# A change to a kernel

A Trainium2 kernel in raw Bass. Each change is traced through the code before it is run; then its result is given, and at the end why.

## The inputs

From the reference program:

~~~python
D_MODEL = 1024
BATCH = 1
SEQ = 512
DEPTH = 2
N_A_LAYERS = DEPTH // 2
N_B_LAYERS = DEPTH - N_A_LAYERS
PLE_DIM = 256
NORM_EPS = 1e-6
DN_HEADS = 8
DN_DK = 128
DN_DV = 128
DN_CONV = 4
DN_CHUNK = 64
DN_QK = DN_HEADS * DN_DK
DN_V = DN_HEADS * DN_DV
DN_IN = 2 * DN_QK + 2 * DN_V + 2 * DN_HEADS
DIL_CONFIGS = ((128, 1), (512, 4), (2048, 16))
N_ATT_GROUPS = len(DIL_CONFIGS)
HEAD_DIM = 128
Q_PER_GROUP = 4
KV_PER_GROUP = 2
Q_REP = Q_PER_GROUP // KV_PER_GROUP
ATT_BLOCK = 128
ALIBI_MAX = 8.0
Q_WIDTH = N_ATT_GROUPS * Q_PER_GROUP * HEAD_DIM
KV_WIDTH = N_ATT_GROUPS * 2 * KV_PER_GROUP * HEAD_DIM
ATT_OUT = Q_PER_GROUP * HEAD_DIM
MOE_GROUPS = 4
MOE_EXPERTS_PER_GROUP = 8
MOE_EXPERTS = MOE_GROUPS * MOE_EXPERTS_PER_GROUP
MOE_TOPK = 2
MOE_HIDDEN = 512
MOE_BLOCK = 128
kernel_name = 'yoco_deltanet_dilated_hmoe'
~~~

The reference program's inputs, by name, type and shape:

~~~text
x: float32 [1, 512, 1024]
p: float32 [2, 1, 512, 256]
a_norm: float32 [1, 1024]
a_w_in: float32 [1, 1024, 4112]
a_conv: float32 [1, 4, 3072]
a_A_log: float32 [1, 8]
a_dt_bias: float32 [1, 8]
a_o_norm: float32 [1, 128]
a_w_out: float32 [1, 1024, 1024]
kv_norm: float32 [1024]
w_kv: float32 [1024, 1536]
k_norm: float32 [3, 128]
b_norm: float32 [1, 1024]
b_w_q: float32 [1, 1024, 1536]
b_q_norm: float32 [1, 3, 128]
b_w_out: float32 [1, 512, 1024]
ffn_norm: float32 [2, 1024]
w_router_group: float32 [2, 1024, 4]
b_router_group: float32 [2, 4]
w_router_expert: float32 [2, 1024, 32]
b_router_expert: float32 [2, 32]
w1: float32 [2, 32, 1024, 512]
w3: float32 [2, 32, 1024, 512]
w2: float32 [2, 32, 512, 1024]
ple_norm: float32 [2, 1024]
w_ple_gate: float32 [2, 1024, 1024]
w_ple_proj: float32 [2, 256, 1024]
~~~

## The kernel

This version passes the check below. Parts that the changes do not touch are left out, as marked.

~~~python
from contextlib import ExitStack
import concourse.bass as bass
from concourse import mybir
import numpy as np
F32 = mybir.dt.float32
BF16 = mybir.dt.bfloat16
F32R = mybir.dt.float32r
I32 = mybir.dt.int32
ACT = mybir.ActivationFunctionType
ALU = mybir.AluOpType
AX = mybir.AxisListType
P = 128
D = 1024
SEQ = 512
NT = SEQ // P
DC = D // P
HALF = 512
EPS = 1e-6
PLE = 256
HEADS, DK = 8, 128
# ... lines 21 to 96 left out
def prefetch_experts(sp, k, layer, slots=range(RING)):
# ... lines 98 to 128 left out
def store_rows(sp, k, layer, tiles, settled):
    for t in tiles:
        sp.wait_ge(*settled[t])
        sp.dma_start(k.rows[layer][t * P:(t + 1) * P, :], k.H[:, t, :]).then_inc(k.s_rows, 16)
# ... lines 133 to 138 left out
def gate(k, layer, half):
# ... lines 140 to 146 left out
def norm_semaphores(k, tag):
    s = Net()
    (s.ss, s.var, s.std, s.rstd, s.turned, s.xnT, s.xnT_odd) = (
        k.sem(f"{tag}_{name}") for name in ("ss", "var", "std", "rstd", "turned", "xnT", "xnT_odd"))
# ... lines 151 to 155 left out
def norm_chunk(pe, s, c):
    pe.wait_ge(s.xnT_odd if c % 2 else s.xnT, c // 2 + 1)
def norm_scalar(act, k, s, gain, fresh=True, meanwhile=None, banks=DC):
# ... lines 159 to 162 left out
    for c in range(1, DC, 2):
        act.wait_ge(s.turned, c + 1)
        act.activation(k.xnT[:, c, :], k.bank[c % banks][:, :], ACT.Copy, scale=gain[:, c:c + 1]).then_inc(s.xnT_odd, 1)
def norm_scalar_rows(act, k, s, arrived=None, tiles=range(0, NT, 2)):
    for t in tiles:
        if arrived:
            act.wait_ge(*arrived[t])
        act.activation(k.xn[:, t, :], k.H[:, t, :], ACT.Square, accum_out=k.ss[:, t:t + 1]).then_inc(s.ss, 1)
    act.wait_ge(s.var, 1)
    act.activation(k.std[:, :], k.var[:, :], ACT.Sqrt).then_inc(s.std, 1)
    act.wait_ge(s.rstd, 1)
    for t in range(1, NT, 2):
        act.activation(k.xn[:, t, :], k.H[:, t, :], ACT.Copy, scale=k.rstd[:, t:t + 1]).then_inc(s.xn_odd, 1)
def load_sqrt_table(act, k):
    act.activation(k.scrap[:, :], k.eps, ACT.Sqrt)
def norm_vector(dve, k, s, gain, fresh=True, banks=DC):
    if fresh:
        norm_vector_rows(dve, k, s)
    for c in range(0, DC, 2):
        dve.wait_ge(s.turned, c + 1)
        dve.tensor_scalar(k.xnT[:, c, :], k.bank[c % banks][:, :], gain[:, c:c + 1], None,
                          ALU.mult).then_inc(s.xnT, 1)
def norm_vector_rows(dve, k, s, arrived=None, tiles=range(1, NT, 2)):
# ... lines 186 to 192 left out
    dve.tensor_scalar(k.var[:, :], k.ss[:, :], 1.0 / D, EPS, ALU.mult, ALU.add).then_inc(s.var, 1)
    dve.wait_ge(s.std, 1)
    dve.reciprocal(k.rstd[:, :], k.std[:, :]).then_inc(s.rstd, 1)
    dve.wait_ge(s.rstd, 1)
    for t in range(0, NT, 2):
        dve.tensor_scalar(k.xn[:, t, :], k.H[:, t, :], k.rstd[:, t:t + 1], None, ALU.mult).then_inc(s.xn, 1)
def squares_scalar(act, k, s, t, out):
    act.activation(out, k.H[:, t, :], ACT.Square, accum_out=k.ss[:, t:t + 1]).then_inc(s.ss, 1)
# ... lines 201 to 203 left out
def variance(dve, k, s, by_scalar, by_vector):
    dve.wait_ge(s.ss_odd, by_vector)
    dve.wait_ge(s.ss, by_scalar)
    dve.tensor_scalar(k.var[:, :], k.ss[:, :], 1.0 / D, EPS, ALU.mult, ALU.add).then_inc(s.var, 1)
# ... lines 208 to 210 left out
def inverse_deviation(dve, k, s):
    dve.wait_ge(s.std, 1)
    dve.reciprocal(k.rstd[:, :], k.std[:, :]).then_inc(s.rstd, 1)
def raw_chunk_scalar(act, k, s, c, gain, banks):
    act.wait_ge(s.turned, c + 1)
    act.activation(k.xnT[:, c, :], k.bank[c % banks][:, :], ACT.Copy, scale=gain[:, c:c + 1]).then_inc(s.xnT_odd, 1)
def raw_chunk_vector(dve, k, s, c, gain, banks):
    dve.wait_ge(s.turned, c + 1)
    dve.tensor_scalar(k.xnT[:, c, :], k.bank[c % banks][:, :], gain[:, c:c + 1], None, ALU.mult).then_inc(s.xnT, 1)
# ... lines 220 to 259 left out
def raw_chunk(act, k, g, n):
    act.wait_ge(g.turned, n + 1)
    c = TURNED[n]
    act.activation(undivided(k, c), k.bank[c][:, :], ACT.Copy, scale=k.g_a[:, c:c + 1]).then_inc(g.raw, 1)
def input_scalar(act, k, g):
    for t in range(0, NT, 2):
        act.wait_ge(*g.x[t])
        act.activation(input_squares(k, t), k.H[:, t, :], ACT.Square, accum_out=k.ss[:, t:t + 1]).then_inc(g.ss, 1)
# ... lines 268 to 274 left out
def input_vector(dve, k, g):
# ... lines 276 to 281 left out
    dve.tensor_scalar(k.var[:, :], k.ss[:, :], 1.0 / D, EPS, ALU.mult, ALU.add).then_inc(g.var, 1)
    dve.wait_ge(g.std, 1)
    dve.reciprocal(k.rstd[:, :], k.std[:, :]).then_inc(g.rstd, 1)
    dve.wait_ge(g.rstd, 1)
    dve.wait_ge(g.ident, 16)
    for t in range(NT):
        dve.tensor_scalar(diagonal(k)[:, t, :], k.ident, k.rstd[:, t:t + 1], None, ALU.mult).then_inc(g.diag, 1)
# ... lines 289 to 291 left out
    for c in range(DC):
        dve.wait_ge(g.raw, TURNED.index(c) + 1)
        dve.tensor_tensor(k.xnT[:, c, :], undivided(k, c), deviations_row(k), ALU.mult).then_inc(g.xnT, 1)
# ... lines 295 to 306 left out
        last = pe.matmul(k.bank[ROW_CHUNK][:, t * P:(t + 1) * P], k.ones, diagonal(k)[:, t, :], start=True, stop=True)
    last.then_inc(g.spread, 1)
def input_chunk(pe, g, c):
    pe.wait_ge(g.xnT, c + 1)
# ... lines 311 to 318 left out
        last = pe.matmul(k.bank[2 + j][part_of(j), :], k.w_ab[:, c, :], k.xnT[:, c, :], start=(c < PARTS),
                         stop=(c >= DC - PARTS), skip_group_check=True)
# ... lines 321 to 326 left out
        last = pe.matmul(k.bank[2][:, t * 2 * HEADS:(t + 1) * 2 * HEADS], k.by_gate[:, t * P:(t + 1) * P], k.folded[:, :],
                         start=True, stop=True)
    last.then_inc(g.ab, 1)
def gates_pool(pool, k, g):
# ... lines 331 to 333 left out
    for j in range(1, PARTS):
        if j > 1:
            pool.wait_ge(g.folds, j - 1)
        pool.tensor_tensor(k.folded[:, :], first, k.ident[:, part_of(j)], ALU.add).then_inc(g.folds, 1)
# ... lines 338 to 343 left out
def gates_scalar(act, k, g):
# ... lines 345 to 356 left out
    act.activation(k.beta[:, :, :], ab[:, :, 0:HEADS], ACT.Exp, scale=-1.0).then_inc(g.eb, 1)
    act.activation(k.sp[:, :, :], k.sp[:, :, :], ACT.Exp, scale=-1.0).then_inc(g.es, 1)
# ... lines 359 to 428 left out
def invert_blocks(pool, k, s, g):
    part = slice(64 * g, 64 * (g + 1))
    L = k.Lb[part, :].rearrange("p (i j) -> p i j", i=BLOCK)
    T = k.Tb[part, :].rearrange("p (i j) -> p i j", i=BLOCK)
# ... lines 433 to 436 left out
    for j in range(BLOCK - 1):
        below = BLOCK - 1 - j
        step = k.step[part, 0:below * (j + 1)].rearrange("p (i c) -> p i c", i=below)
# ... lines 440 to 447 left out
def delta(k, loads, following):
# ... lines 449 to 452 left out
    bank = k.bank
# ... lines 454 to 459 left out
    def joined(a, l, t=None):
        a = a[:, 0:NT * P // 2] if t is None else a[:, t * P // 2:(t + 1) * P // 2]
        return a.rearrange("p (n b) -> p n b", b=1 << l)
    low, high = slice(0, P // 2), slice(P // 2, P)
    sides = ((slice(0, P), slice(0, P)), (low, high))
    with nc_block(k) as block:
        @block.tensor
        def _(pe):
            def queries_keys(h):
# ... lines 469 to 471 left out
                for j in range(2):
                    if h:
                        pe.wait_ge(s.conv, 2 * h - 1 + j)
                    for c in range(DC):
                        m = pe.matmul(bank[j][:, :], w[:, c, j, :], k.xnT[:, c, :], start=(c == 0), stop=(c == DC - 1))
# ... lines 477 to 479 left out
            def first_queries():
                w = load_half_head(k, 0, 0)[0].rearrange("p (c j n) -> p c j n", c=DC, j=2)
                pe.wait_ge(g.first_half, 16)
                for n, c in enumerate(TURNED):
# ... lines 484 to 490 left out
            def first_keys():
                w = load_half_head(k, 0, 0)[0].rearrange("p (c j n) -> p c j n", c=DC, j=2)
                for c in range(DC):
                    m = pe.matmul(bank[1][:, :], w[:, c, 1, :], k.xnT[:, c, :], start=(c == 0), stop=(c == DC - 1))
# ... lines 495 to 497 left out
            def values_gates(h):
                pe.wait_ge(s.vz_landed[h % 2], 16 * (h // 2 + 1))
                w = load_half_head(k, h, 1)[0].rearrange("p (c j n) -> p c j n", c=DC, j=2)
                for j in range(2):
# ... lines 502 to 505 left out
                    for c in range(DC):
                        m = pe.matmul(bank[j][:, :], w[:, c, j, :], k.xnT[:, c, :], start=(c == 0), stop=(c == DC - 1))
# ... lines 508 to 510 left out
            def unit(u, chunks):
                n, t = u // NT, u % NT
                for c in chunks:
                    w = k.w_out_late[c] if n else R.flat(0)[:, c * HALF:(c + 1) * HALF]
# ... lines 515 to 668 left out
        def _(dve):
            def conv(x, out, at, arrived, stepped, finished, taps=range(CONV)):
                which, h = at
                tap = lambda n: k.conv_w[:, which, h * CONV + n:h * CONV + n + 1]
                for n in taps:
# ... lines 674 to 678 left out
                    ins = dve.scalar_tensor_tensor(out[:, n:], x[:, 0:SEQ - n], tap(CONV - 1 - n), out[:, n:],
                                                   ALU.mult, ALU.add)
# ... lines 681 to 756 left out
            def remainder(h, t):
                dve.wait_ge(s.tok, 2 * h + 2)
                dve.wait_ge(s.kS, 3 * h + t)
                dve.scalar_tensor_tensor(k.vb[:, t, :], tile(bank[2], t), head_of(k.beG, h)[:, t:t + 1], k.vb[:, t, :],
                                         ALU.mult, ALU.add).then_inc(s.r, 1)
            def recur(h):
# ... lines 763 to 783 left out
                for t in range(NT - 1):
# ... lines 785 to 788 left out
                    else:
                        dve.wait_ge(s.St, 3 * h + t)
                        dve.scalar_tensor_tensor(new, old, head_of(k.eGlast, h)[:, t:t + 1], tile(bank[4], t),
                                                 ALU.mult, ALU.add).then_inc(s.St, 1)
# ... lines 793 to 819 left out
            for u in range(2 * NT):
                dve.wait_ge(done, u + 1)
                out = k.H[:, u % NT, u // NT * HALF:(u // NT + 1) * HALF]
                dve.tensor_tensor(out, out, bank[OUT_BANKS[u]][:, :], ALU.add).then_inc(added, 1)
        @block.scalar
        def _(act):
# ... lines 826 to 846 left out
            def keys(h):
# ... lines 848 to 850 left out
                for j in range(2):
                    act.wait_ge(s.ln, 2 * h + j + 1)
                    act.activation(k.rnorm[:, j, :], k.rnorm[:, j, :], ACT.Exp, scale=-0.5).then_inc(s.rn, 1)
                act.wait_ge(s.clip, 2 * h + 1)
                act.activation(k.L[:, h, :, :], k.L[:, h, :, :], ACT.Exp, scale=-1.0).then_inc(s.dec, 1)
# ... lines 856 to 866 left out
            def root(h):
                act.wait_ge(s.oss, h + 1)
                act.activation(k.rnorm[:, 2, :], bank[2][:, :], ACT.Ln, bias=k.eps[:, 0:1],
                               scale=1.0 / DK).then_inc(s.ln_o, 1)
                act.wait_ge(s.ln_o, h + 1)
                act.activation(k.rnorm[:, 2, :], k.rnorm[:, 2, :], ACT.Exp, scale=-0.5).then_inc(s.rn_o, 1)
# ... lines 873 to 904 left out
        def _(sp):
# ... lines 906 to 918 left out
            def export(h):
                sp.wait_ge(s.L, h + 1)
                out = k.L_blocks[h // GROUP].rearrange("(r h t) (i j) -> h r i t j", r=per, h=GROUP, i=BLOCK)
                for r in range(per):
                    rows = slice(r * BLOCK, (r + 1) * BLOCK)
# ... lines 924 to 927 left out
            def scatter(group):
                sp.wait_ge(s.flipped, group + 1)
                for which, src in ((0, k.Tb), (1, k.Lb)):
                    for r in range(per):
                        rows = slice(r * BLOCK, (r + 1) * BLOCK)
                        out = k.inverses[which, GROUP * group:GROUP * (group + 1), :, rows, rows].rearrange(
                            "h t i j -> (h t) i j")
                        at = 64 * group + 16 * r
                        sp.dma_start(out, src[at:at + 16, :].rearrange("p (i j) -> p i j", i=BLOCK)).then_inc(s.returned, 16)
# ... lines 937 to 944 left out
            def w_out_first():
                sp.wait_ge(s.proj_qk, 2 * HEADS)
                sp.dma_start(R.flat(0).rearrange("p (h n) -> p h n", h=HEADS),
                             k.w_out[:, :, 0:HALF]).then_inc(R.landed[0], 16)
            def w_out_late(heads):
                for h in heads:
                    sp.dma_start(k.w_out_late[h], k.w_out[:, h, HALF:]).then_inc(s.w_late, 16)
# ... lines 952 to 980 left out
ROWS = P // 4
NSCORE = 4 * P
NEAR_STEPS = P + 3 * ROWS
# ... lines 984 to 989 left out
def key_semaphores(k, tag):
    s = feature_semaphores(k, tag)
    (s.ss, s.ss_odd, s.var, s.std, s.rstd, s.xn, s.xn_odd, s.turned, s.xnT, s.xnT_odd, s.vproj, s.v, s.xh, s.xh_odd, s.xq) = (
        k.sem(f"{tag}_{name}") for name in
        ("ss", "ss_odd", "var", "std", "rstd", "xn", "xn_odd", "turned", "xnT", "xnT_odd", "vproj", "v", "xh", "xh_odd",
# ... lines 995 to 1016 left out
def root_logarithm(act, k, s, n, bank):
# ... lines 1018 to 1020 left out
    act.activation(k.rnorm[:, n % 2, :], bank[:, :], ACT.Ln, bias=k.eps, scale=1.0 / HD).then_inc(s.ln, 1)
def root_power(act, k, s, n):
    act.wait_ge(s.ln, n + 1)
    act.activation(k.rnorm[:, n % 2, :], k.rnorm[:, n % 2, :], ACT.Exp, scale=-0.5).then_inc(s.rn, 1)
# ... lines 1025 to 1032 left out
        out, bank, rnorm = in_residues(out), residues(bank[:, :]), residues(rnorm)
    else:
        bank = bank[:, :]
    dve.scalar_tensor_tensor(out, bank, gain, rnorm, ALU.mult, ALU.mult).then_inc(s.out, 1)
class Keys:
# ... lines 1038 to 1044 left out
    def tensor(self, pe):
        k, s, bank = self.k, self.s, self.k.bank
# ... lines 1047 to 1051 left out
        def project(j, tokens):
            w = self.weights(j // KVPG)[:, :, j % KVPG * HD:(j % KVPG + 1) * HD]
            for c in range(DC):
                last = pe.matmul(bank[(j + 2) % 4][:, tokens], w[:, c, :], k.xnT[:, c, tokens], start=(c == 0), stop=(c == DC - 1))
# ... lines 1056 to 1058 left out
        for j in range(KVPG):
            project(j, slice(0, AHEAD * P))
# ... lines 1061 to 1068 left out
        pe.wait_ge(s.xnT, 1)
        pe.wait_ge(s.xnT_odd, 1)
        for j in range(KVPG):
            project(j, slice(AHEAD * P, SEQ)).then_inc(s.proj, 1)
        sums(0)
        for j in range(KVPG, self.heads):
# ... lines 1075 to 1078 left out
            project(j, slice(0, SEQ)).then_inc(s.proj, 1)
            sums(j - 1)
        w = k.ring[:, 3:3 + GROUPS, :].rearrange("p g (c n) -> p g c n", c=DC)[:, :, :, KVPG * HD:]
        for n, (strided, d) in enumerate(self.units()):
# ... lines 1083 to 1087 left out
            for c in range(DC):
                if strided:
                    last = pe.matmul(bank[6 + n % 2][:, :], k.xnT[:, c, d::4], w[:, 1:, c, :], start=(c == 0),
                                     stop=(c == DC - 1))
                else:
                    last = pe.matmul(bank[6 + n % 2][:, 0:KVPG * HD], k.xnT[:, c, d * P:(d + 1) * P], w[:, 0, c, :],
# ... lines 1094 to 1097 left out
    def scalar(self, act):
        k, s, bank = self.k, self.s, self.k.bank
        act.wait_ge(*k.left.summed)
        act.activation(k.xn_last[:, HALF:], k.H[:, AHEAD, HALF:], ACT.Square, accum_out=k.ss[:, 0:1]).then_inc(s.ss, 1)
        act.wait_ge(s.var, 1)
        act.activation(k.std[:, AHEAD:NT], k.var[:, AHEAD:NT], ACT.Sqrt).then_inc(s.std, 1)
        act.wait_ge(s.rstd, 1)
        act.activation(k.xn_last[:, 0:HALF], k.H[:, AHEAD, 0:HALF], ACT.Copy, scale=k.rstd[:, AHEAD:NT]).then_inc(s.xn_odd, 1)
        act.wait_ge(s.turned, 2)
        for c in range(4):
            last = act.activation(k.xnT[:, 4 + c, AHEAD * P:], bank[7][:, c * P:(c + 1) * P], ACT.Copy,
                                  scale=k.g_kv[:, 4 + c:5 + c])
# ... lines 1110 to 1119 left out
        for c in range(DC):
            act.activation(k.xhT[:, c, :], k.xhT[:, c, :], ACT.Copy, scale=k.g_b[:, c:c + 1]).then_inc(s.xq, 1)
    def vector(self, dve):
        k, s, bank = self.k, self.s, self.k.bank
        dve.wait_ge(s.ss, 1)
        dve.tensor_tensor(k.ss[:, AHEAD:NT], k.ss[:, AHEAD:NT], k.ss[:, 0:1], ALU.add).then_inc(s.ss_odd, 1)
        dve.wait_ge(s.ss_odd, 1)
        dve.tensor_scalar(k.var[:, AHEAD:NT], k.ss[:, AHEAD:NT], 1.0 / D, EPS, ALU.mult, ALU.add).then_inc(s.var, 1)
        dve.wait_ge(s.std, 1)
        dve.reciprocal(k.rstd[:, AHEAD:NT], k.std[:, AHEAD:NT]).then_inc(s.rstd, 1)
        dve.wait_ge(s.rstd, 1)
        dve.tensor_scalar(k.xn_last[:, HALF:], k.H[:, AHEAD, HALF:], k.rstd[:, AHEAD:NT], None, ALU.mult).then_inc(s.xn, 1)
        dve.wait_ge(s.turned, 1)
        low = bank[6][:, :].rearrange("p (c n) -> p c n", c=4)
        dve.tensor_tensor(k.xnT[:, 0:4, AHEAD * P:], low, bcast(k.g_kv[:, 0:4], 2, P), ALU.mult).then_inc(s.xnT, 1)
# ... lines 1135 to 1140 left out
        for n, (strided, d) in enumerate(self.units()):
# ... lines 1142 to 1149 left out
def attention(k, preceding, load_out, following, block, past):
# ... lines 1151 to 1153 left out
    bank, R = k.bank, k.R
# ... lines 1155 to 1175 left out
    def _(pe):
# ... lines 1177 to 1198 left out
        def output(out, u, chunks, first, last):
            t, n = place(u)
            w = k.w_out_b
            for c in chunks:
                ins = pe.matmul(out[:, :], k.aoT[:, c, t * P:(t + 1) * P], w[:, c, n * HALF:(n + 1) * HALF],
# ... lines 1204 to 1206 left out
        def scores(b):
# ... lines 1208 to 1214 left out
            for g in (1, 2):
                for d in range(4):
                    at = n * P + d * ROWS
                    last = pe.matmul(out[d * ROWS:(d + 1) * ROWS, (g + 1) * P:(g + 2) * P], k.qT[:, g * QPG + qh, at:at + ROWS],
# ... lines 1219 to 1227 left out
        def combine(b):
            qh, n = blocks[b]
            head = qh // 2
            mine = slice(head * HD, (head + 1) * HD)
# ... lines 1232 to 1239 left out
            if n == NT - 1:
                for g in (1, 2):
                    for d in range(4):
                        at = (g - 1) * P + d * ROWS
                        last = pe.matmul(bank[OUT][:, d * P:(d + 1) * P], k.V[:, g, d, mine], k.PTb[:, :, at:at + ROWS], start=False,
# ... lines 1245 to 1295 left out
    def _(dve):
        def scaled(n):
            dve.wait_ge(q.rn, n + 1)
            for t in range(NT):
                tile = slice(t * P, (t + 1) * P)
# ... lines 1301 to 1303 left out
        def biased(b):
# ... lines 1305 to 1309 left out
            dve.scalar_tensor_tensor(sc[:, lo:2 * P], k.dist[:, lo:2 * P], -slope(0, qh), scores[:, lo:2 * P],
                                     ALU.mult, ALU.add)
            for g in (1, 2):
                here = slice((g + 1) * P, (g + 2) * P)
                at = 2 * P + (g - 1) * NEAR_STEPS + (NT - 1 - n) * ROWS
                last = dve.scalar_tensor_tensor(sc[:, here], k.dist[:, at:at + P], -slope(g, qh), scores[:, here],
                                                ALU.mult, ALU.add)
# ... lines 1317 to 1328 left out
        def add(out_bank, u, times):
            t, n = place(u)
            out = k.H[:, t, n * HALF:(n + 1) * HALF]
# ... lines 1332 to 1334 left out
            dve.tensor_tensor(out, out, out_bank[:, :], ALU.add).then_inc(s.added, 1)
        def add_early(u):
            add(bank[early_bank_of(u)], u, u + 1)
# ... lines 1338 to 1360 left out
        for u in range(2 * NT):
            add(bank[FINAL[u]], u, EARLY_UNITS + u + 1)
# ... lines 1363 to 1412 left out
def route_semaphores(k, layer):
    s = norm_semaphores(k, f"rt{layer}")
    (s.logits, s.gdiff, s.gexp, s.ediff, s.eexp, s.chosen, s.ranks, s.most, s.steps, s.places,
     s.parts, s.extra, s.sums, s.cleared, s.both, s.even, s.odd, s.product, s.kept, s.found) = (
        k.sem(f"rt{layer}_{name}") for name in
        ("logits", "gdiff", "gexp", "ediff", "eexp", "chosen", "ranks", "most", "steps", "places",
         "parts", "extra", "sums", "cleared", "both", "even", "odd", "product", "kept",
# ... lines 1420 to 1424 left out
        last = pe.matmul(out[:, :], memory.inputs[:, c, t * P:(t + 1) * P], memory.weights[:, c, :],
                         start=(c == 0), stop=(c == 1))
# ... lines 1427 to 1432 left out
def early_second(pe, k, s, layer):
    pe.wait_ge(k.s_p, 16 * 3 * (layer + 1))
    for t in range(EARLY_SECOND):
        from_p(pe, k, k.early_second_p, k.bank[early_bank(t)], t).then_inc(s.product, 1)
def first_half(pe, k, s, tiles):
    for t in tiles:
        if t == NT - 1:
            pe.wait_ge(s.kept, 1)
        from_p(pe, k, k.early_p, k.bank[product_bank(t)], t).then_inc(s.product, 1)
def keep_half(act, k, s, tiles):
    for t in tiles:
        act.wait_ge(s.product, EARLY_SECOND + t + 1)
        act.activation(k.product[:, t, :], k.bank[product_bank(t)][:, :], ACT.Copy).then_inc(s.kept, 1)
def keep_second(act, k, s):
    act.wait_ge(s.parts, 1)
    for t in range(EARLY_SECOND):
        act.wait_ge(s.product, t + 1)
        act.activation(k.y[:, t * HALF:(t + 1) * HALF], k.bank[early_bank(t)][:, :], ACT.Copy).then_inc(s.kept, 1)
def route_tensor(pe, k, s, layer, settled):
# ... lines 1452 to 1455 left out
    for c in range(DC):
        norm_chunk(pe, s, c)
        last = pe.matmul(k.bank[c % 2][c % 2 * ODD:c % 2 * ODD + LOGITS, :], k.w_router[:, layer, c, :], k.xnT[:, c, :],
# ... lines 1459 to 1477 left out
        last = pe.matmul(out, k.ones_b, k.M[:, u, :], start=(u == 0), stop=(u == NT - 1))
# ... lines 1479 to 1503 left out
def route_vector(dve, k, s, layer, settled):
# ... lines 1505 to 1508 left out
    for t in range(1, NT, 2):
# ... lines 1510 to 1512 left out
        squares_vector(dve, k, s, t, k.product[:, 2:4, :].rearrange("p t n -> p (t n)"))
# ... lines 1514 to 1518 left out
    dve.wait_ge(s.rstd, 1)
# ... lines 1520 to 1522 left out
    odd = slice(ODD, ODD + LOGITS)
# ... lines 1524 to 1526 left out
    for t in range(NT):
        dve.wait_ge(s.logits, t + 1)
        logits = dve.scalar_tensor_tensor(lg[:, t, :], k.bank[2 + t][:, 0:LOGITS], k.rstd[:, t:t + 1],
                                          k.b_router[:, layer, :], ALU.mult, ALU.add)
# ... lines 1531 to 1539 left out
    ch.link(dve.tensor_tensor(
        el[:, :, :].rearrange("p t (g e) -> p t g e", g=MG),
        lg[:, :, MG:].rearrange("p t (g e) -> p t g e", g=MG),
        bcast(k.gq[:, :, :], 3, ME), ALU.add))
# ... lines 1544 to 1548 left out
        last = dve.max_index(k.best_at[:, t, :], k.best[:, t, :], el[:, t, :])
# ... lines 1550 to 1553 left out
    ch.link(dve.tensor_copy(k.at[:, :, :], k.best_at[:, :, 0:2]))
    experts = bcast(k.iota[:, 0:EXPERTS], 1, NT)
    dve.tensor_tensor(k.oh1[:, :, :], experts, bcast(k.at[:, :, 0], 2, EXPERTS), ALU.is_equal).then_inc(s.found, 1)
    ch.link(dve.tensor_tensor(k.oh2[:, :, :], experts, bcast(k.at[:, :, 1], 2, EXPERTS), ALU.is_equal))
    dve.wait_ge(s.found, NT)
    dve.tensor_tensor(k.ed[:, :], k.best[:, :, 1], k.best[:, :, 0], ALU.subtract).then_inc(s.ediff, 1)
    dve.tensor_tensor(k.M[:, :, :], k.oh1[:, :, :], k.oh2[:, :, :], ALU.add).then_inc(s.chosen, 1)
# ... lines 1561 to 1564 left out
    ch.link(dve.tensor_tensor(k.rank[:, :, :], k.rank[:, :, :], raw, ALU.add))
def split_deviations(dve, k, ch):
    parts = k.aux[:, :, :, RSTD:PARTED]
    ch.link(dve.tensor_copy(parts[:, :, :, 0], bcast(k.rstd[:, :], 2, PAIRS)))
    ch.link(dve.tensor_tensor(k.gs[:, :], k.rstd[:, :], parts[:, :, 0, 0], ALU.subtract))
    ch.link(dve.tensor_copy(parts[:, :, :, 1], bcast(k.gs[:, :], 2, PAIRS)))
    ch.link(dve.tensor_tensor(parts[:, :, :, 2], bcast(k.gs[:, :], 2, PAIRS), parts[:, :, :, 1], ALU.subtract))
def route_pool(pool, k, s, layer, settled):
# ... lines 1573 to 1576 left out
    pool.tensor_tensor(k.both[:, :], k.ident[:, 0:LOGITS], k.ident[:, ODD:ODD + LOGITS], ALU.add).then_inc(s.both, 1)
def weigh_tokens(dve, k, s):
    ch = s.chain
    dve.wait_ge(s.gexp, 1)
    ch.link(dve.tensor_reduce(k.gs[:, :], k.ge[:, :, :], AX.X, ALU.add))
    dve.wait_ge(s.eexp, 1)
    ch.link(dve.scalar_tensor_tensor(k.gs[:, :], k.e2[:, :], 1.0, k.gs[:, :], ALU.add, ALU.mult))
    ch.link(dve.reciprocal(k.c1[:, :], k.gs[:, :]))
    ch.link(dve.tensor_tensor(k.c1[:, :], k.c1[:, :], k.rstd[:, :], ALU.mult))
# ... lines 1586 to 1588 left out
    ch.link(dve.tensor_tensor(k.Wt[:, :, :], k.oh1[:, :, :], k.oh2[:, :, :], ALU.add))
# ... lines 1590 to 1630 left out
        last = pe.matmul(k.bank[bank][:, 0:2], k.slot1h[:, t, :],
                         k.aux[:, t, bass.ds(pair, 1), PLACE:WEIGHT].rearrange("p q s -> p (q s)"),
                         start=(t == 0), stop=(t == NT - 1))
# ... lines 1634 to 1636 left out
        last = pe.matmul(k.bank[5][:, 0:PARTED - WEIGHT], k.slot1h[:, t, :],
                         k.aux[:, t, bass.ds(pair, 1), WEIGHT:PARTED].rearrange("p q s -> p (q s)"),
                         start=(t == 0), stop=(t == NT - 1))
    last.then_inc(s.weighed, 1)
def place_slots(dve, k, s, pair, i, alone=False, bank=4):
    dve.wait_ge(s.ids, i + 1)
    held = k.held[:, bass.ds(pair, 1)]
    dve.tensor_reduce(held, k.bank[bank][:, 0:2], AX.X, ALU.add).then_inc(s.held, 1)
# ... lines 1645 to 1647 left out
    dve.tensor_scalar(k.index[:, :], held, float(ABSENT), None, ALU.add).then_inc(s.index, 1)
def weigh_slots(dve, k, s, pair, i):
    dve.wait_ge(s.weighed, i + 1)
    dve.tensor_reduce(k.slot_rstd[:, bass.ds(pair, 1)], k.bank[5][:, RSTD - WEIGHT:PARTED - WEIGHT], AX.X, ALU.add)
    for e in range(2):
        half = slice(e * SLOTS, (e + 1) * SLOTS)
        last = dve.tensor_reduce(k.slot_weight[half, bass.ds(pair, 1)], k.bank[5][half, 3 * e:3 * e + 3], AX.X, ALU.add)
# ... lines 1655 to 1671 left out
        last = pe.transpose(k.bank[4 + half][:, c * P:(c + 1) * P], k.xg[:, 4 * half + c::DC], k.ident)
# ... lines 1673 to 1683 left out
def parts_of(k, n):
    return [part[:, n * HALF:(n + 1) * HALF] for part in (k.high, k.low)]
# ... lines 1686 to 1693 left out
        last = dve.tensor_scalar(k.Sb[:, t * P:(t + 1) * P], k.iota, k.held[:, bass.ds(pair, 1)], float(ABSENT - t * P),
                                 ALU.subtract, ALU.is_equal)
# ... lines 1696 to 1702 left out
def add_results(dve, k, s, i, js):
    for j in js:
        n, t = j // NT, j % NT
        dve.wait_ge(s.spread, 8 * i + j + 1)
        out = k.H[:, t, n * HALF:(n + 1) * HALF]
        dve.tensor_tensor(out, out, k.bank[6 + j % 2][:, :], ALU.add).then_inc(s.added, 1)
# ... lines 1709 to 1715 left out
def add_last(dve, k, s, js):
    for j in js:
        n, t = j // NT, j % NT
        dve.wait_ge(s.spread, j + 1)
        out = k.H[:, t, n * HALF:(n + 1) * HALF]
        dve.tensor_tensor(out, out, k.bank[last_bank(j)][:, :], ALU.add).then_inc(s.added, 1)
def spread_last(pe, k, s, marked):
    pe.wait_ge(*marked)
    for j in range(2 * NT):
# ... lines 1725 to 1729 left out
        for q, part in enumerate(parts_of(k, n)):
            last = pe.matmul(k.bank[last_bank(j)][:, :], k.Sb[:, t * P:(t + 1) * P], part, start=(q == 0), stop=(q == 1))
        last.then_inc(s.spread, 1)
def spread(pe, k, s, i, js, alone=False):
    for j in js:
# ... lines 1735 to 1740 left out
        for m, part in enumerate(parts_of(k, n)):
            last = pe.matmul(k.bank[6 + j % 2][:, :], k.Sb[:, t * P:(t + 1) * P], part, start=(m == 0), stop=(m == 1))
        last.then_inc(s.spread, 1)
def expert_up(pe, k, m, half, memory, out, done, arrived, each=None, apart=None):
# ... lines 1745 to 1747 left out
    for c in range(DC // 2):
        at = half * DC // 2 + c
        for e in range(2):
            rows = w[:, c, e, :] if apart is None or c < DC // 2 - 1 else apart[:, e * HALF:(e + 1) * HALF]
            last = pe.matmul(out[e * SLOTS:(e + 1) * SLOTS, :], k.xT[:, at, e * SLOTS:(e + 1) * SLOTS], rows,
                             start=(at == 0), stop=(at == DC - 1))
# ... lines 1754 to 1759 left out
        last = pe.transpose(k.bank[0][:, c * P:(c + 1) * P], k.h[:, c::FC], k.ident)
# ... lines 1761 to 1775 left out
def down_product(pe, k, piece, c, n, apart=None):
    w = quarter(piece, c % 2 * 2 + n).rearrange("p (e n) -> p e n", e=2)
    if apart is not None:
        w = apart[:, :, n, :]
    for e in range(2):
        last = pe.matmul(k.bank[2 + n][e * SLOTS:(e + 1) * SLOTS, :], k.hT[:, c, e * SLOTS:(e + 1) * SLOTS], w[:, e, :],
                         start=(c == 0), stop=(c == FC - 1), skip_group_check=True)
    return last
LAST_ORDER = ((2, 0), (3, 0), (2, 1), (3, 1))
def last_pieces_arrived(pe, k, s, layer):
    landed = landed_counts(k, layer)
    for m in (4, 5):
# ... lines 1788 to 1790 left out
        for at in range(QUARTERS - 1):
            if m == 5:
                pe.wait_ge(s.last_landed[at], 16)
def expert_down_last(pe, k, s, last_s, layer):
# ... lines 1795 to 1806 left out
    for at, (c, n) in enumerate(LAST_ORDER):
        if at < QUARTERS - 1:
            pe.wait_ge(s.last_landed[at], 16)
        else:
            arrived(5)
        last = down_product(pe, k, slot_memory(k, 5), c, n)
        if c == FC - 1:
            last.then_inc(last_s.yps, 1)
def activate_hidden(act, k, s, i, pair, alone=False):
# ... lines 1816 to 1818 left out
    act.activation(k.h[:, :], k.bank[0][:, :], ACT.Silu, scale=k.slot_rstd[:, bass.ds(pair, 1)]).then_inc(s.silu, 1)
    act.wait_ge(s.hidden_turned, i + 1)
    act.activation(k.hT[:, :, :], k.bank[0][:, :].rearrange("p (c n) -> p c n", c=FC), ACT.Copy).then_inc(s.hT, 1)
def scale_results(act, k, s, i, alone=False):
# ... lines 1823 to 1826 left out
    for n in range(2):
        act.wait_ge(s.yps, 2 * i + n + 1)
        act.activation(parts_of(k, n)[0], k.bank[2 + n][:, :], ACT.Copy, scale=k.weight_now[:, 0:1]).then_inc(s.high, 1)
def scale_last(act, k, s, last):
# ... lines 1831 to 1833 left out
    for n in range(2):
        act.wait_ge(last.yps, n + 1)
        act.activation(parts_of(k, n)[0], k.bank[2 + n][:, :], ACT.Copy, scale=k.weight_now[:, 0:1]).then_inc(last.high, 1)
# ... lines 1837 to 1873 left out
        expert_up(pe, k, 1, 1, memory, k.bank[1], s.h3, arrived, apart=k.early_quarter if first else None)
# ... lines 1875 to 1893 left out
    identify_tokens(pe, k, s, 1, 1, bank=SECOND_IDS)
# ... lines 1895 to 1900 left out
    pair(turns, 0, last=True)
# ... lines 1902 to 1931 left out
    place_slots(dve, k, s, 1, 1, bank=SECOND_IDS)
# ... lines 1933 to 1944 left out
def experts_fetch(pool, k, s, r, layer):
    pool.wait_ge(k.s_rows, 16 * NT * (layer + 1))
    pool.wait_ge(r.product, EARLY_SECOND)
# ... lines 1948 to 1953 left out
def experts_loads(sp, k, s, r, layer):
# ... lines 1955 to 1965 left out
    def load_last(m, src):
        if m == PIECES - 1:
# ... lines 1968 to 1970 left out
            for at, (c, n) in enumerate(LAST_ORDER):
                which = c % 2 * 2 + n
                sp.dma_start(quarter(slot_memory(k, slot), which), quarter(src, which)).then_inc(
                    s.last_landed[at] if at < QUARTERS - 1 else landed[slot], 16)
    def load_of(j, q, pieces=range(PIECES)):
        def load(m, src):
# ... lines 1977 to 1980 left out
            if j is not None and n >= SLOTS_IN_RING:
                sem, count = ended(s, n - SLOTS_IN_RING)
                sp.wait_ge(sem, j * (TURN * (2 if sem is s.yps else 1)) + count)
            elif j is not None:
                sem, count = ended(s, TURN * PIECES + n - SLOTS_IN_RING)
                sp.wait_ge(sem, (j - 1) * (TURN * (2 if sem is s.yps else 1)) + count)
# ... lines 1987 to 1989 left out
            if j is None and n - SLOTS_IN_RING in SHARED:
# ... lines 1991 to 2061 left out
def embed_semaphores(k, layer):
    s = norm_semaphores(k, f"pe{layer}")
    (s.gate, s.sig, s.prod, s.sum, s.p, s.gates) = (
        k.sem(f"pe{layer}_{name}") for name in ("gate", "sig", "prod", "sum", "p", "gates"))
# ... lines 2066 to 2073 left out
def turn_ahead(pe, k, a, chunks):
# ... lines 2075 to 2077 left out
    for c in chunks:
        if c >= 4:
            pe.wait_ge(a.xnT_odd if c % 2 else a.xnT, c // 2 - 1)
# ... lines 2081 to 2083 left out
def ahead_scalar(act, k, s, a, j):
    t = j // 2
    if j % 2 and t < AHEAD:
        if t == AHEAD - 1:
            load_sqrt_table(act, k)
        act.wait_ge(s.sum, j + 1)
        act.activation(rows_ahead(k, t), k.H[:, t, :], ACT.Square, accum_out=k.ss[:, t:t + 1]).then_inc(a.ss, 1)
        if t == AHEAD - 1:
            act.wait_ge(a.var, 1)
            act.activation(k.std[:, 0:AHEAD], k.var[:, 0:AHEAD], ACT.Sqrt).then_inc(a.std, 1)
            act.wait_ge(a.rstd, 1)
            act.activation(rows_ahead(k, 1), k.H[:, 1, :], ACT.Copy, scale=k.rstd[:, 1:2]).then_inc(a.xn_odd, 1)
            act.activation(k.scrap[:, :], k.eps, ACT.Sigmoid)
    if j == 2 * AHEAD:
        act.wait_ge(s.sum, j + 1)
        act.activation(k.product[:, 0, :], k.H[:, AHEAD, 0:HALF], ACT.Square, accum_out=k.ss[:, AHEAD:NT]).then_inc(a.ss, 1)
        for c in range(1, DC, 2):
            act.wait_ge(a.turned, c + 1)
            act.activation(k.xhT[:, c, 0:AHEAD * P], k.bank[2 + c % 4][:, 0:AHEAD * P], ACT.Copy).then_inc(a.xnT_odd, 1)
            act.wait_ge(a.xnT_odd, c // 2 + 1)
            last = act.activation(k.xnT[:, c, 0:AHEAD * P], k.xhT[:, c, 0:AHEAD * P], ACT.Copy, scale=k.g_kv[:, c:c + 1])
        last.then_inc(a.keys, 1)
def ahead_vector(dve, k, s, a, j):
    if j == 2 * AHEAD - 1:
        dve.wait_ge(a.ss, AHEAD)
        dve.tensor_scalar(k.var[:, 0:AHEAD], k.ss[:, 0:AHEAD], 1.0 / D, EPS, ALU.mult, ALU.add).then_inc(a.var, 1)
        dve.wait_ge(a.std, 1)
        dve.reciprocal(k.rstd[:, 0:AHEAD], k.std[:, 0:AHEAD]).then_inc(a.rstd, 1)
        dve.wait_ge(a.rstd, 1)
        for t in range(0, AHEAD, 2):
            dve.tensor_scalar(rows_ahead(k, t), k.H[:, t, :], k.rstd[:, t:t + 1], None, ALU.mult).then_inc(a.xn, 1)
    if j == 2 * AHEAD:
        for c in range(0, DC, 2):
            dve.wait_ge(a.turned, c + 1)
            dve.tensor_copy(k.xhT[:, c, 0:AHEAD * P], k.bank[2 + c % 4][:, 0:AHEAD * P]).then_inc(a.xnT, 1)
# ... lines 2119 to 2124 stand in the diff
    for j in range(2 * NT):
        t, n = j // 2, j % 2
        if j == 0:
            pe.wait_ge(s.gates, 16)
            norm_chunk(pe, s, DC - 4)
        elif j == 1:
            R.arrived(pe, GATE)
# ... lines 2132 to 2137 stand in the diff
            if a and j == 2 * NT - 1 and c == DC // 2:
                turn_ahead(pe, k, a, range(DC // 2, DC))
            last = pe.matmul(k.bank[j % 2][:, :], k.xnT[:, c, t * P:(t + 1) * P], w[:, c, :],
                             start=(c == 0), stop=(c == DC - 1))
        last.then_inc(s.gate, 1)
        if a and j == 2 * AHEAD:
            turn_ahead(pe, k, a, range(DC // 2))
    R.taken(GATE, s.gate, 2 * NT)
def embed_scalar(act, k, s, a, layer):
    for c in range(1, DC, 2):
        raw_chunk_scalar(act, k, s, c, k.g_ple[:, layer, :], 4)
    act.wait_ge(s.rstd, 1)
    for j in range(2 * NT):
# ... lines 2151 to 2156 stand in the diff
            ahead_scalar(act, k, s, a, j)
    if layer == 0:
        load_sqrt_table(act, k)
def embed_vector(dve, k, s, r, a, layer):
    for c in range(0, DC, 2):
        raw_chunk_vector(dve, k, s, c, k.g_ple[:, layer, :], 4)
    dve.wait_ge(r.kept, NT + EARLY_SECOND)
    for j in range(2 * NT):
        t, n = j // 2, j % 2
# ... lines 2166 to 2171 stand in the diff
        dve.tensor_tensor(out, out, k.sg[:, j % 2, :], ALU.add).then_inc(s.sum, 1)
        if a:
            ahead_vector(dve, k, s, a, j)
def feed_forward(k, layer, following, block, before):
    r = route_semaphores(k, layer)
    s = expert_semaphores(k, f"mx{layer}")
    m = more_semaphores(k, layer)
    last = last_semaphores(k, layer)
    R = k.R
    e = embed_semaphores(k, layer)
    a = norm_semaphores(k, "ahead") if layer == 0 else None
    if a:
        row_semaphores(k, a, "ahead")
        a.keys = k.sem("ahead_keys")
    s.frees = (s.half0, s.h1, s.half2, s.h3, s.half4, s.yps)
    settled = [(last.added, NT + t + 1) for t in range(NT)]
    by_scalar, by_vector = (0, 1, 2), (3,)
    @block.tensor
    def _(pe):
        route_tensor(pe, k, r, layer, before)
# ... lines 2192 to 2239 left out
        route_pool(pool, k, r, layer, before)
        experts_fetch(pool, k, s, r, layer)
        more_experts(pool, k, m, r, layer, lambda n, i, pair: fetch_rows(pool, k, s, layer, i, alone=True))
    @block.sync
    def _(sp):
        def more(slot, src):
            sp.dma_start(slot_memory(k, slot), src).then_inc(m.landed, 16)
        experts_loads(sp, k, s, r, layer)
        sp.wait_ge(*ended(s, PAIRS * PIECES - 7))
        for dst, src in embedded(k, layer):
            sp.dma_start(dst, src).then_inc(e.p, 16)
        sp.wait_ge(*ended(s, PAIRS * PIECES - 8))
        sp.dma_start(*gate(k, layer, 0)).then_inc(e.gates, 16)
        sp.wait_ge(*ended(s, (PAIRS - 1) * PIECES + GATE))
        sp.dma_start(*gate(k, layer, 1)).then_inc(k.R.landed[GATE], 16)
        def load_more(n, i, pair):
            sp.wait_ge(s.yps, 2 * i)
            load_expert_pair(k, layer, pair, more)
        more_experts(sp, k, m, r, layer, load_more,
                     first=lambda: sp.wait_ge(*s.gate_landed),
                     then=lambda: sp.dma_start(*gate(k, layer, 1)).then_inc(m.reloaded, 16))
# ... lines 2261 to 2270 stand in the diff
        k.left.gated, k.left.keys = (e.gate, 2 * NT), (a.keys, 2)
def nc_block(k):
    return k.nc.Block()
def host_distances():
    row = np.arange(P)
    d, j = row // ROWS, row % ROWS
    back = P + (4 * j + d)[:, None] - np.arange(2 * P)[None, :]
    parts = [np.where((back >= 0) & (back <= WINDOW), back, BIG)]
    steps = j[:, None] + (P - ROWS) - np.arange(NEAR_STEPS)[None, :]
    for every in (1, 4):
        parts.append(np.where((steps >= 0) & (steps % every == 0), 4.0 * steps, BIG))
    return np.concatenate(parts, axis=1).astype(np.float32)
CONSTS = (("ident", P), ("ones", P), ("iota", P), ("first", EXPERTS), ("eps", 1), ("place", 2 * NT))
TRIANGLES = (("before", P), ("upto", P))
def host_constants():
    i = np.arange(P)
    t = {
        "ident": np.eye(P),
        "ones": np.ones((P, P)),
        "before": (i[:, None] < i[None, :]),
# ... lines 2291 to 2303 left out
def build(nc, t, out):
    with ExitStack() as ctx:
# ... lines 2306 to 2317 left out
        k.bank = [ctx.enter_context(nc.psum_tensor(f"bank{i}", [P, HALF], F32)) for i in range(8)]
        k.w1, k.w3, k.w2, k.w_heads, k.p_t = (t[name] for name in ("w1", "w3", "w2", "w_heads", "p_t"))
        k.w_gate, k.w_proj = t["w_ple_gate"], t["w_ple_proj"]
        k.out_t = out[0].rearrange("(t p) d -> p t d", p=P)
        k.ring = sb("ring", [P, RING, 4096])
        k.H = sb("H", [P, NT, D])
# ... lines 2324 to 2327 left out
        k.late_p.weights, k.late_p.inputs = (
            k.ring3[:, 1, at:at + 1024].rearrange("p (c n) -> p c n", c=2) for at in (0, 1024))
        k.xnT = k.ring2[:, 0, :].rearrange("p (c n) -> p c n", c=DC)
        k.xn = k.ring2[:, 1, :].rearrange("p (t d) -> p t d", t=NT)
        k.xhT = k.ring2[:, 1, :].rearrange("p (c n) -> p c n", c=DC)
        k.rows = [nc.dram_tensor(f"rows{layer}", (SEQ, D), F32, kind="Internal").ap() for layer in range(2)]
        k.consts = sb("consts", [P, sum(n for _, n in CONSTS)])
# ... lines 2335 to 2348 left out
        (k.ss, k.var, k.std, k.rstd) = (
            sb(name, [P, NT]) for name in
            ("ss", "var", "std", "rstd"))
# ... lines 2352 to 2354 left out
        k.s_out = k.sem("stored")
# ... lines 2356 to 2370 left out
        with phase():
# ... lines 2372 to 2383 left out
            k.y = sb("y", [P, D])
# ... lines 2385 to 2389 left out
            k.best, k.at = (best[:, at:at + NT * n].rearrange("p (t n) -> p t n", t=NT) for at, n in ((0, 8), (64, 2)))
            k.best_at = sb("best_at", [P, NT, 8], mybir.dt.uint32)
            k.lg, k.gd, k.gq, k.ge = (
                k.y[:, at:at + NT * n].rearrange("p (t e) -> p t e", t=NT)
                for at, n in ((HALF, MG + EXPERTS), (HALF + 256, MG), (HALF + 320, MG), (HALF + 384, MG)))
            k.product = sb("product", [P, NT, HALF])
            k.by_expert, k.both = k.product[:, 0, :], k.product[:, 1, 0:LOGITS]
            sb("below", [P, 64])
            k.xg = sb("xg", [P, D])
            k.sg = sb("sg", [P, 2, HALF])
            k.h, k.hT = k.sg[:, 0, :], k.sg[:, 1, :].rearrange("p (c n) -> p c n", c=FC)
            k.xT = sb("xT", [P, DC, 2 * SLOTS])
            with phase():
                k.early_quarter = sb("early_quarter", [P, 2 * HALF])
                k.early_piece = sb("early_piece", [P, 2, 2, HALF])
            k.Sb, _ = sb("Sb", [P, SEQ], F32R), sb("between", [P, SEQ])
            k.high, k.low = (sb(name, [P, D], F32R) for name in ("high", "low"))
# ... lines 2407 to 2410 left out
            k.early_p.weights = k.sg[:, :, :]
        with phase():
            spare = sb("spare", [P, 2 * HALF])
# ... lines 2414 to 2446 left out
            def loads(sp, g, weights):
                x = t["x"][0].rearrange("(t p) d -> p t d", p=P)
                for n in range(NT):
                    sp.dma_start(k.H[:, n, :], x[:, n, :]).then_inc(*g.x[n])
# ... lines 2451 to 2472 left out
            (k.T, k.V) = (shared[:, at:at + 1024].rearrange("p (b t n) -> p b t n", b=2, t=NT) for at in (5632, 6656))
            k.zeros = k.T[:, 0, :, :].rearrange("p t n -> p (t n)")
            k.w_out_late = ([spare[:, n * HALF:(n + 1) * HALF] for n in range(2)]
                            + [a[:, n * HALF:(n + 1) * HALF] for a in (k.Lb, k.Tb) for n in range(2)]
# ... lines 2477 to 2480 left out
            part = lambda at, n: by_head[:, at * SEQ:(at + n) * SEQ]
            four = lambda a: a.rearrange("p (t n) -> p t n", t=NT)
            k.qk = part(0, 4).rearrange("p (b j n) -> p b j n", b=2, j=2)
            k.sqr = part(4, 2).rearrange("p (j n) -> p j n", j=2)
            k.cv = by_head[:, 6 * SEQ:9 * SEQ].rearrange("p (j n) -> p j n", j=3)
            k.dif, k.glogB = (four(part(at, 1)) for at in (9, 10))
            k.eGrow = k.rnorm[:, 2, :]
            k.C = part(4, 2).rearrange("p (l t n) -> p l t n", l=JOINS, t=NT)
            k.kd, k.vb, k.us = (four(part(at, 1)) for at in (10, 1, 2))
            k.X = part(0, 1)[:, 0:NT * P // 2]
            k.osq, k.og = (part(at, 1) for at in (6, 7))
# ... lines 2492 to 2509 left out
        def group(w, slot, g):
            return (k.R.flat(slot).rearrange("p (c n) -> p c n", c=DC),
                    w.rearrange("(p c) n -> p c n", c=DC)[:, :, g * HALF:(g + 1) * HALF])
# ... lines 2513 to 2568 left out
def kernel(**inputs):
# ... lines 2570 to 2576 left out
    for name in ("w1", "w3", "w2"):
        by_quarter = data[name].reshape(2, PAIRS, 2, P, 2, QUARTERS, HALF)
# ... lines 2579 to 2586 left out
    for what in ("w", "b"):
        data[f"{what}_router"] = _np.concatenate(
            [_np.asarray(inputs[f"{what}_router_{part}"]) for part in ("group", "expert")], axis=-1)
# ... lines 2590 to 2598 left out
    out = nc.dram_tensor("out_0", (1, SEQ, D), F32, kind="ExternalOutput").ap()
# ... lines 2600 to 2602 left out
~~~

## The check

Each version is built for the chip and then run in the instruction-level simulator with its race detector on. The run must end, and the outputs must be finite and agree with the reference within bounds. A version can fail by a data race, a semaphore race, a deadlock, NaN or inf, wrong values, a read of memory that it has not written, or a refusal by the build. The simulator fills memory that was never written with NaN and refuses most reads of bytes that still belong to an earlier tile. The race detector takes semaphore waits and drains, with what follows from them, as order. Queue order serves between TensorE's matmuls and transposes, except in the row-tile case below; on another engine it does not order a compute instruction's write after an earlier compute instruction's read, whatever the distance. It also counts as data races, when nothing orders them, two engines on one PSUM bank and 32-partition quadrant, reads included; two matmuls from different row tiles of one tiling mode into one bank and quadrant; and two Pool instructions in which different Q7 cores both read or both write the same 16 partitions, the cores being counted from each operand's start partition. A wait on an engine's compute instruction covers its earlier compute instructions. Most reads of SBUF or PSUM bytes last written under another tensor's name are refused, padding included.

## Change 1, to the kernel above

~~~diff
--- before.py
+++ after.py
@@ -2119,6 +2119,8 @@
             dve.wait_ge(a.xnT, c // 2 + 1)
             last = dve.tensor_scalar(k.xnT[:, c, 0:AHEAD * P], k.xhT[:, c, 0:AHEAD * P], k.g_kv[:, c:c + 1], None, ALU.mult)
         last.then_inc(a.keys, 1)
+def final_columns(part):
+    return slice(part * HALF // 2, (part + 1) * HALF // 2)
 def embed_tensor(pe, k, s, a):
     R = k.R
     turn_residual(pe, k, s, 4)
@@ -2132,6 +2134,14 @@
         else:
             pe.wait_ge(s.prod, j - 1)
         w = (k.ring3[:, 0, :], R.flat(GATE))[n].rearrange("p (c n) -> p c n", c=DC)
+        if a is None and j == 2 * NT - 1:
+            for part in range(2):
+                at = final_columns(part)
+                for c in range(DC):
+                    last = pe.matmul(k.bank[1][:, at], k.xnT[:, c, t * P:(t + 1) * P], w[:, c, at],
+                                     start=(c == 0), stop=(c == DC - 1))
+                last.then_inc(s.gate, 1)
+            break
         for c in range(DC):
             if j == 0:
                 norm_chunk(pe, s, c)
@@ -2151,6 +2161,12 @@
         act.wait_ge(s.gate, j + 1)
         if j >= 2:
             act.wait_ge(s.sum, j - 1)
+        if a is None and j == 2 * NT - 1:
+            for part in range(2):
+                act.wait_ge(s.gate, j + 1 + part)
+                act.activation(k.sg[:, 1, final_columns(part)], k.bank[1][:, final_columns(part)], ACT.Sigmoid,
+                               scale=k.rstd[:, NT - 1:NT]).then_inc(s.sig, 1)
+            break
         act.activation(k.sg[:, j % 2, :], k.bank[j % 2][:, :], ACT.Sigmoid,
                        scale=k.rstd[:, j // 2:j // 2 + 1]).then_inc(s.sig, 1)
         if a:
@@ -2166,6 +2182,15 @@
         dve.wait_ge(s.sig, j + 1)
         early = k.y[:, t * HALF:(t + 1) * HALF] if t < EARLY_SECOND else None
         product = k.product[:, t, :] if n == 0 else k.bank[4 + t][:, :] if early is None else early
+        if a is None and j == 2 * NT - 1:
+            for part in range(2):
+                at = final_columns(part)
+                dve.wait_ge(s.sig, j + 1 + part)
+                dve.tensor_tensor(k.sg[:, 1, at], k.sg[:, 1, at], product[:, at], ALU.mult).then_inc(s.prod, 1)
+                dve.wait_ge(s.prod, j + 1 + part)
+                out = k.H[:, t, HALF + part * HALF // 2:HALF + (part + 1) * HALF // 2]
+                dve.tensor_tensor(out, out, k.sg[:, 1, at], ALU.add).then_inc(s.sum, 1)
+            break
         dve.tensor_tensor(k.sg[:, j % 2, :], k.sg[:, j % 2, :], product, ALU.mult).then_inc(s.prod, 1)
         dve.wait_ge(s.prod, j + 1)
         out = k.H[:, t, n * HALF:(n + 1) * HALF]
@@ -2261,10 +2286,13 @@
         if following:
             following(sp)
         else:
-            for t in range(NT):
+            for t in range(NT - 1):
                 sp.wait_ge(e.sum, 2 * (t + 1))
                 sp.dma_start(k.out_t[:, t, :], k.H[:, t, :]).then_inc(k.s_out, 16)
-            sp.wait_ge(k.s_out, 16 * NT)
+            for n, at in enumerate((slice(0, HALF), slice(HALF, HALF + HALF // 2), slice(HALF + HALF // 2, D))):
+                sp.wait_ge(e.sum, 2 * (NT - 1) + n + 1)
+                sp.dma_start(k.out_t[:, NT - 1, at], k.H[:, NT - 1, at]).then_inc(k.s_out, 16)
+            sp.wait_ge(k.s_out, 16 * (NT - 1) + 16 * 3)
     if layer == 0:
         k.left = Net()
         k.left.summed, k.left.active = (e.sum, 2 * NT), (e.sig, 2 * NT)
~~~

### Trace

Step 1. The hunks in order.
- Hunk 1 adds `final_columns(part)`: slices 0:256 and 256:512 for HALF = 512.
- Hunk 2 (`embed_tensor`): for `a is None` and j = 7, the eight-matmul group over `bank[1][:, :]` becomes two groups of eight, on columns 0:256 and 256:512 of `bank[1]`. Each increments `s.gate`, then the loop breaks.
- Hunk 3 (`embed_scalar`): the last Sigmoid is split in two, reading `bank[1]` halves and writing `k.sg[:, 1, ...]` halves, with two increments of `s.sig`.
- Hunk 4 (`embed_vector`): the last multiply and add are split, with two increments each of `s.prod` and `s.sum`.
- Hunk 5 (stores): tiles 0 to 2 go whole; tile 3 goes as columns 0:512, 512:768 and 768:1024. The final wait on `k.s_out` becomes 16·3 + 48.

Step 2. When the new path runs. `a = norm_semaphores(k, "ahead") if layer == 0 else None`, so `a is None` holds in layer 1 only. Layer 0 keeps its loops and its `k.left` counts `(e.sum, 2 * NT)` and `(e.sig, 2 * NT)`. The new names are local apart from `final_columns`, which is at module level. In hunk 2, `t` is 3 and `w` is the n = 1 view [P, 8, 512], so `w[:, c, at]` is [128, 256]. `k.xnT[:, c, 384:512]` is [128, 128]. The output is 128 partitions by 256 fp32, 1 KiB inside one 2 KiB bank, which is legal.

Step 3. Semaphore values by hand. Trips j = 0 to 6 each increment `s.gate` once, giving 7; trip 7 gives 8 after part 0 and 9 after part 1. On ScalarE, trip 7 first does `act.wait_ge(s.gate, j + 1)`, that is 8, then part 0 waits 8 again and part 1 waits 9. `s.sig` ends at 9. VectorE waits `s.sig` 8 then 9; `s.prod` becomes 8 then 9, matching `dve.wait_ge(s.prod, j + 1 + part)`; `s.sum` becomes 8 then 9. No trip waits for a count that nobody produces. Each of these semaphores has one producing engine.

Step 4. The middle trip and the entry to trip 7. Trip 5 writes `bank[1]`, ScalarE reads it and raises `s.sig` to 6, and VectorE waits for that and raises `s.prod` to 6. PE in trip 7 does `pe.wait_ge(s.prod, j - 1)`, that is 6. So trip 5's read of `bank[1]` is finished before part 0 writes. That entry is ordered.

Step 5. Does the second group's `start=True` harm the first half's numbers? The PSUM page of the Trainium skill says that it clears the written bits over the whole bank for the quadrants touched, not the data. Part 0's eight matmuls are all issued before part 1's first, and TensorE completes matmuls in order. Part 0 needs no further accumulation. Its values stay, and part 1's columns start by overwriting. The values are right.

Step 6. What does PE do between the two groups? The loop body is `last.then_inc(s.gate, 1)` and then immediately the next `part`, whose first matmul is `pe.matmul(k.bank[1][:, at], ..., start=(c == 0), ...)` with `at` = 256:512. No `pe.wait_ge` stands between them. Once part 0's eighth matmul completes, `s.gate` is 8 and eight matmuls into `bank[1]` columns 256:512 follow, on all 128 partitions.

ScalarE is waiting for exactly 8. Assuming that its sum wait of 6 is met, it then issues `act.activation(k.sg[:, 1, 0:256], k.bank[1][:, 0:256], ACT.Sigmoid, ...)`. This reads `bank[1]`, partitions 0 to 127.

Is there any path ordering this read against the part 1 matmuls? The matmuls wait on nothing that follows the read. The read waits on `s.gate` 8, which only part 0's last matmul reaches; the value 9 comes with the end of part 1 and gates only the second activation. So the read is ordered neither before the part 1 writes nor after them.

Step 7. Do disjoint columns save it? The collision unit is the bank and 32-partition quadrant. The PSUM page of the Trainium skill states that a TensorE write and a ScalarE read on the same bank and quadrant collide even on disjoint columns, with wrong data possible. The stated check counts two engines on one bank and quadrant, reads included. Both accesses cover all four quadrants of bank 1. In the old code all eight matmuls were finished before `s.gate` reached 8, so the read had no partner. This is a PSUM bank race, and it needs no rare timing: the missing order is there on every schedule.

Step 8. The VectorE side. For n = 1 and t = 3, `product` is `k.bank[7][:, :]` or a slice of `k.y`, depending on `EARLY_SECOND`, whose value is in omitted lines. Either way, VectorE reads halves of something other than bank 1, and `[:, at]` on it is a legal slice. In layer 1, `embed_tensor` writes only banks 0 and 1 in its loop. With one PSUM input at most, the operand is legal.

The `k.sg[:, 1, 0:256]` multiply follows `s.sig` 8. ScalarE meanwhile writes columns 256:512 of `sg`, which are different SBUF bytes. The reuse of `sg` slot 1 after trip 5 is covered by `act.wait_ge(s.sum, j - 1)`, that is 6. The in-place add waits for its product at 8 or 9.

Step 9. The stores. The waits `e.sum` 2, 4 and 6 serve tiles 0, 1 and 2. The pieces of tile 3 wait 7, 8 and 9: the left half is added in trip 6 (count 7), columns 512:768 at 8, and 768:1024 at 9. The `out` slices `HALF + part * HALF // 2` give 512:768 and 768:1024, so they agree. Six DMAs add 96 to `k.s_out`, and the wait is 48 + 48 = 96. These close cleanly.

Step 10. Weighing. Counts, slices, values and stores agree. The one fault is in steps 6 and 7: part 0's Sigmoid read of `bank[1]` against part 1's unwaited matmuls into the same bank and quadrants. No deadlock or build refusal appears that would come before it. A data race report, a PSUM bank conflict in layer 1's last gate half, is the forecast.

Verdict before the run: it fails with a data race (chance of passing: 4 in 100).

### Result

The version failed with a data race.

~~~text
PsumBankConflict: PSUM bank conflict (core 0): Activation READ(bank1) and the earlier PE WRITE(bank1) both use PSUM bank 1, partitions 0-31, and nothing orders them: the earlier instruction is PE instruction #4510 and engine Activation is only synchronized with PE instructions through #4502.
Prior Instruction I-9929 :  PE Matmult out=[dt.float32@bank1_set+256:[[512, 128], [1, 256]]] in=[dt.float32@ring_1_set+3840:[[24576, 128], [1, 256]], dt.float32@ring2_3_set+3968:[[8192, 128], [1, 128]]] start_tensor_calc=False stop_tensor_calc=True tile_size=(128, 128) tile_position=(0, 0)  update:S[pe1_gate]++1
Current Instruction I-10702 : ACT Activation wait:S[pe1_gate]>=8 out=[dt.float32@sg_45_set+512:[[1024, 128], [1, 256]]] in=[dt.float32@bank1_set:[[512, 128], [1, 256]], 0, dt.float32@rstd_19_set+3:[[4, 128], [1, 1]], 0] func=ActivationFunctionType.Sigmoid  update:S[pe1_sig]++1
~~~

## Trying a fix

Step 6 found this: PE instruction #4510 writes `bank1` at +256 (part 1) while the Activation waiting for `pe1_gate` 8 reads `bank1`, synchronized only through #4502. Part 1 needs another bank: bank 0, once trip 6's Sigmoid has read it, `s.sig` 7.

~~~diff
--- before.py
+++ after.py
@@ -2138,6 +2138,7 @@
             for part in range(2):
                 at = final_columns(part)
+                pe.wait_ge(s.sig, j - 1 + part)
                 for c in range(DC):
-                    last = pe.matmul(k.bank[1][:, at], k.xnT[:, c, t * P:(t + 1) * P], w[:, c, at],
+                    last = pe.matmul(k.bank[1 - part][:, at], k.xnT[:, c, t * P:(t + 1) * P], w[:, c, at],
                                      start=(c == 0), stop=(c == DC - 1))
                 last.then_inc(s.gate, 1)
@@ -2165,5 +2166,5 @@
             for part in range(2):
                 act.wait_ge(s.gate, j + 1 + part)
-                act.activation(k.sg[:, 1, final_columns(part)], k.bank[1][:, final_columns(part)], ACT.Sigmoid,
+                act.activation(k.sg[:, 1, final_columns(part)], k.bank[1 - part][:, final_columns(part)], ACT.Sigmoid,
                                scale=k.rstd[:, NT - 1:NT]).then_inc(s.sig, 1)
             break
~~~

Part 0 keeps bank 1 and part 1 takes bank 0, so the first Sigmoid shares no bank with part 1. The wait for `s.sig` 7 puts trip 6's read of bank 0 before part 1 writes it. That count needs only `s.gate` 7 and `s.sum` 5, both reached without part 1, so no deadlock arises. The remaining risk is a second fault behind the first, and the stores and counts close by hand. Chance of passing: 93 in 100.

The patched version passed the check.

The pass confirms that part 1 in bank 0, behind `s.sig` 7, no longer conflicts with the first Sigmoid; the patched version was not run on a chip. It cures the fault. The split stays, but part 1 now waits for trip 6's Sigmoid; for part 0 the wait repeats what `s.prod` 6 gives. `R.taken(GATE, s.gate, 2 * NT)` still counts 8, although layer 1 now ends at 9, and could be mended; what uses that count stands in left-out lines.

## Why change 1 failed

The rule that decides the case is in the check and on the PSUM page of the Trainium skill: two engines on one bank and 32-partition quadrant conflict when nothing orders them, even on disjoint columns. Before the change, all eight matmuls finished before the count of 8, and `embed_tensor` wrote nothing to the bank after them. By the PSUM page, a run on a chip would go wrong whenever the two accesses overlap: `PSUM_COLLISION`, and mostly wrong data in the read.

The trace in hindsight. The forecast before the run was right, and by the true cause. Steps 6 and 7 decided it, and the message bears out step 7, that disjoint columns do not help. The recount agrees: gate 8 and 9, `s.sum` 7, 8 and 9 for the last tile's stores, and 96 for `k.s_out`. Step 8 met the left-out value of `EARLY_SECOND`, but both branches were covered. The patched version keeps the split counts and stores, and it passed the check.

To carry over. When one matmul group is split so that another engine can read its first part early, check that the later part does not go to the same PSUM bank and quadrants without a wait that orders it and that read; disjoint columns do not separate them. The same holds for any two engines that access one bank and quadrant, reads included.
